# Placement of the adaptive-modulation reduction matmuls in the background generator schedule of the FFN and output projection

A Trainium2 kernel in Tile, reviewed for correctness before it was run.

## The reference

~~~python
import math
import jax, jax.numpy as jnp
from jax import lax
import numpy as np
D_MODEL = 1024
BATCH = 1
SEQ = 512
DEPTH = 2
CHUNK = 64
Q_BLOCK = 128
D_MIX = D_MODEL
SSD_WIDTH = D_MIX // 2
SSD_HEAD_DIM = 64
SSD_HEADS = SSD_WIDTH // SSD_HEAD_DIM
SSD_GROUPS = 2
SSD_HPG = SSD_HEADS // SSD_GROUPS
SSD_STATE = 128
SSD_CONV = 4
SSD_CONV_DIM = SSD_WIDTH + 2 * SSD_GROUPS * SSD_STATE
SSD_IN = SSD_WIDTH + SSD_CONV_DIM + SSD_HEADS
FOX_WIDTH = D_MIX // 4
FOX_HEAD_DIM = 64
FOX_HEADS = FOX_WIDTH // FOX_HEAD_DIM
FOX_IN = 3 * FOX_WIDTH + FOX_HEADS
SCONV_WIDTH = D_MIX - SSD_WIDTH - FOX_WIDTH
SCONV_K = 3
SCONV_IN = 3 * SCONV_WIDTH
D_IN_PROJ = SSD_IN + FOX_IN + SCONV_IN
D_FF = 2816
ALPHA = (2 * DEPTH) ** 0.25
BETA = (8 * DEPTH) ** -0.25
LN_EPS = 1e-5
RMS_EPS = 1e-5
N_SUB = 3
kernel_name = "hybrid_ssd_fox_shortconv_macaron_deepnorm_adaln"
def layer_norm(x, g, b):
    xf = x.astype(jnp.float32)
    mu = jnp.mean(xf, axis=-1, keepdims=True)
    var = jnp.mean(jnp.square(xf - mu), axis=-1, keepdims=True)
    return ((xf - mu) * lax.rsqrt(var + LN_EPS) * g + b).astype(x.dtype)
def causal_depthwise_conv(x, w, b=None):
    k_w, ch = w.shape
    y = lax.conv_general_dilated(
        x, w[:, None, :], window_strides=(1,), padding=[(k_w - 1, 0)],
        dimension_numbers=("NWC", "WIO", "NWC"), feature_group_count=ch)
    return y if b is None else y + b
def swiglu_ffn(h, w_in, w_out):
    gate, up = jnp.split(h @ w_in, 2, axis=-1)
    return (jax.nn.silu(gate) * up) @ w_out
def segsum(a):
    t = a.shape[-1]
    cs = jnp.cumsum(a, axis=-1)
    diff = cs[..., :, None] - cs[..., None, :]
    mask = jnp.tril(jnp.ones((t, t), dtype=bool))
    return jnp.where(mask, diff, -jnp.inf)
def ssd_chunked_scan(xdt, a, bm, cm):
    b, seq, g, e, p = xdt.shape
    n = bm.shape[-1]
    nc = seq // CHUNK
    xdt = xdt.reshape(b, nc, CHUNK, g, e, p)
    bm = bm.reshape(b, nc, CHUNK, g, n)
    cm = cm.reshape(b, nc, CHUNK, g, n)
    a = jnp.transpose(a.reshape(b, nc, CHUNK, g, e), (0, 3, 4, 1, 2))
    a_cs = jnp.cumsum(a, axis=-1)
    l_mat = jnp.exp(segsum(a))
    cb = jnp.einsum("bclgn,bcsgn->bgcls", cm, bm)
    y_diag = jnp.einsum("bgcls,bgecls,bcsgep->bclgep", cb, l_mat, xdt)
    decay_states = jnp.exp(a_cs[..., -1:] - a_cs)
    states = jnp.einsum("bclgn,bgecl,bclgep->bcgepn", bm, decay_states, xdt)
    chunk_a = jnp.pad(a_cs[..., -1], ((0, 0), (0, 0), (0, 0), (1, 0)))
    decay_chunk = jnp.exp(segsum(chunk_a))
    states = jnp.concatenate([jnp.zeros_like(states[:, :1]), states], axis=1)
    states_in = jnp.einsum("bgezc,bcgepn->bzgepn", decay_chunk, states)[:, :-1]
    y_off = jnp.einsum("bclgn,bcgepn,bgecl->bclgep", cm, states_in, jnp.exp(a_cs))
    return (y_diag + y_off).reshape(b, seq, g, e, p)
def mamba2_group(proj, conv_w, conv_b, dt_bias, a_log, d_skip, norm_g):
    b, seq, _ = proj.shape
    z, xbc, dt_raw = jnp.split(proj, [SSD_WIDTH, SSD_WIDTH + SSD_CONV_DIM], axis=-1)
    xbc = jax.nn.silu(causal_depthwise_conv(xbc, conv_w, conv_b))
    xs, bm, cm = jnp.split(xbc, [SSD_WIDTH, SSD_WIDTH + SSD_GROUPS * SSD_STATE], axis=-1)
    xs = xs.astype(jnp.float32).reshape(b, seq, SSD_GROUPS, SSD_HPG, SSD_HEAD_DIM)
    bm = bm.astype(jnp.float32).reshape(b, seq, SSD_GROUPS, SSD_STATE)
    cm = cm.astype(jnp.float32).reshape(b, seq, SSD_GROUPS, SSD_STATE)
    dt = jax.nn.softplus(dt_raw.astype(jnp.float32) + dt_bias.astype(jnp.float32))
    dt = dt.reshape(b, seq, SSD_GROUPS, SSD_HPG)
    a_head = -jnp.exp(a_log.astype(jnp.float32)).reshape(SSD_GROUPS, SSD_HPG)
    y = ssd_chunked_scan(xs * dt[..., None], dt * a_head, bm, cm)
    y = y + d_skip.astype(jnp.float32).reshape(SSD_GROUPS, SSD_HPG)[:, :, None] * xs
    y = y.reshape(b, seq, SSD_WIDTH) * jax.nn.silu(z.astype(jnp.float32))
    yg = y.reshape(b, seq, SSD_GROUPS, SSD_WIDTH // SSD_GROUPS)
    yg = yg * lax.rsqrt(jnp.mean(jnp.square(yg), axis=-1, keepdims=True) + RMS_EPS)
    return (yg.reshape(b, seq, SSD_WIDTH) * norm_g).astype(proj.dtype)
def fox_group(proj, f_bias):
    b, seq, _ = proj.shape
    q, k, v, f = jnp.split(proj, [FOX_WIDTH, 2 * FOX_WIDTH, 3 * FOX_WIDTH], axis=-1)
    q = q.reshape(b, seq, FOX_HEADS, FOX_HEAD_DIM)
    k = k.reshape(b, seq, FOX_HEADS, FOX_HEAD_DIM)
    v = v.reshape(b, seq, FOX_HEADS, FOX_HEAD_DIM)
    log_f = jax.nn.log_sigmoid(f.astype(jnp.float32) + f_bias.astype(jnp.float32))
    cum_f = jnp.transpose(jnp.cumsum(log_f, axis=1), (0, 2, 1))
    scale = FOX_HEAD_DIM ** -0.5
    outs = []
    for i in range(seq // Q_BLOCK):
        q0, end = i * Q_BLOCK, (i + 1) * Q_BLOCK
        s = jnp.einsum("bqhd,bkhd->bhqk", q[:, q0:end], k[:, :end]).astype(jnp.float32) * scale
        s = s + cum_f[:, :, q0:end, None] - cum_f[:, :, None, :end]
        mask = jnp.arange(q0, end)[:, None] >= jnp.arange(end)[None, :]
        prob = jax.nn.softmax(jnp.where(mask, s, -jnp.inf), axis=-1)
        outs.append(jnp.einsum("bhqk,bkhd->bqhd", prob.astype(v.dtype), v[:, :end]))
    return jnp.concatenate(outs, axis=1).reshape(b, seq, FOX_WIDTH)
def shortconv_group(proj, conv_w):
    bg, cg, xin = jnp.split(proj, 3, axis=-1)
    return bg * causal_depthwise_conv(cg * xin, conv_w)
def modulate(x, shift, scale):
    return x * (1.0 + scale) + shift
def setup_inputs(seed: int = 0) -> dict:
    key = jax.random.key(seed)
    ks = jax.random.split(key, 24)
    def nrm(k, shape, s):
        return jax.random.normal(k, shape, jnp.float32) * s
    dt0 = jnp.exp(jax.random.uniform(ks[12], (DEPTH, SSD_HEADS), jnp.float32,
                                     minval=math.log(1e-3), maxval=math.log(1e-1)))
    return {
        "x": nrm(ks[0], (BATCH, SEQ, D_MODEL), 1.0),
        "c": nrm(ks[1], (BATCH, D_MODEL), 1.0),
        "ln_in_g": 1.0 + nrm(ks[2], (D_MODEL,), 0.01),
        "ln_in_b": nrm(ks[3], (D_MODEL,), 0.01),
        "ada_w": nrm(ks[4], (DEPTH, D_MODEL, N_SUB * 3 * D_MODEL), 0.5 * D_MODEL ** -0.5),
        "ada_b": nrm(ks[5], (DEPTH, N_SUB * 3 * D_MODEL), 0.01),
        "ffn1_w_in": nrm(ks[6], (DEPTH, D_MODEL, 2 * D_FF), D_MODEL ** -0.5),
        "ffn1_w_out": nrm(ks[7], (DEPTH, D_FF, D_MODEL), BETA * D_FF ** -0.5),
        "mix_w_in": nrm(ks[8], (DEPTH, D_MODEL, D_IN_PROJ), D_MODEL ** -0.5),
        "mix_w_out": nrm(ks[9], (DEPTH, D_MIX, D_MODEL), BETA * D_MIX ** -0.5),
        "ssd_conv_w": nrm(ks[10], (DEPTH, SSD_CONV, SSD_CONV_DIM), SSD_CONV ** -0.5),
        "ssd_conv_b": nrm(ks[11], (DEPTH, SSD_CONV_DIM), 0.01),
        "ssd_dt_bias": dt0 + jnp.log(-jnp.expm1(-dt0)),
        "ssd_a_log": jnp.log(jax.random.uniform(ks[13], (DEPTH, SSD_HEADS), jnp.float32,
                                                 minval=1.0, maxval=16.0)),
        "ssd_d": 1.0 + nrm(ks[14], (DEPTH, SSD_HEADS), 0.01),
        "ssd_norm_g": 1.0 + nrm(ks[15], (DEPTH, SSD_WIDTH), 0.01),
        "fox_f_bias": jax.random.uniform(ks[16], (DEPTH, FOX_HEADS), jnp.float32,
                                         minval=1.0, maxval=5.0),
        "sconv_w": nrm(ks[17], (DEPTH, SCONV_K, SCONV_WIDTH), SCONV_K ** -0.5),
        "ffn2_w_in": nrm(ks[18], (DEPTH, D_MODEL, 2 * D_FF), D_MODEL ** -0.5),
        "ffn2_w_out": nrm(ks[19], (DEPTH, D_FF, D_MODEL), BETA * D_FF ** -0.5),
        "ln_g": 1.0 + nrm(ks[20], (DEPTH, N_SUB, D_MODEL), 0.01),
        "ln_b": nrm(ks[21], (DEPTH, N_SUB, D_MODEL), 0.01),
    }
def reference(x, c, ln_in_g, ln_in_b, ada_w, ada_b, ffn1_w_in, ffn1_w_out,
              mix_w_in, mix_w_out, ssd_conv_w, ssd_conv_b, ssd_dt_bias, ssd_a_log,
              ssd_d, ssd_norm_g, fox_f_bias, sconv_w, ffn2_w_in, ffn2_w_out,
              ln_g, ln_b):
    b = x.shape[0]
    x = layer_norm(x, ln_in_g, ln_in_b)
    c_act = jax.nn.silu(c)
    for l in range(DEPTH):
        mod = (c_act @ ada_w[l] + ada_b[l]).reshape(b, N_SUB, 3, 1, D_MODEL)
        h = modulate(x, mod[:, 0, 0], mod[:, 0, 1])
        y = swiglu_ffn(h, ffn1_w_in[l], ffn1_w_out[l])
        x = layer_norm(ALPHA * x + 0.5 * mod[:, 0, 2] * y, ln_g[l, 0], ln_b[l, 0])
        h = modulate(x, mod[:, 1, 0], mod[:, 1, 1])
        proj = h @ mix_w_in[l]
        p_ssd, p_fox, p_sc = jnp.split(proj, [SSD_IN, SSD_IN + FOX_IN], axis=-1)
        y_ssd = mamba2_group(p_ssd, ssd_conv_w[l], ssd_conv_b[l], ssd_dt_bias[l],
                             ssd_a_log[l], ssd_d[l], ssd_norm_g[l])
        y_fox = fox_group(p_fox, fox_f_bias[l])
        y_sc = shortconv_group(p_sc, sconv_w[l])
        y = jnp.concatenate([y_ssd, y_fox, y_sc], axis=-1) @ mix_w_out[l]
        x = layer_norm(ALPHA * x + mod[:, 1, 2] * y, ln_g[l, 1], ln_b[l, 1])
        h = modulate(x, mod[:, 2, 0], mod[:, 2, 1])
        y = swiglu_ffn(h, ffn2_w_in[l], ffn2_w_out[l])
        x = layer_norm(ALPHA * x + 0.5 * mod[:, 2, 2] * y, ln_g[l, 2], ln_b[l, 2])
    return x
_first_inputs = setup_inputs
def setup_inputs(seed=0):
    import zlib
    import numpy as np
    out = dict(_first_inputs(seed))
    spreads = {}
    factors = {'ln_in_g': 22.481,
     'ln_in_b': 24.184,
     'ada_b': 8.0,
     'ssd_conv_b': 8.0,
     'ssd_a_log': 7.722,
     'ssd_d': 50.471,
     'ssd_norm_g': 52.766,
     'fox_f_bias': 22.672}
    for name, (base, spread) in spreads.items():
        noise = np.random.default_rng([zlib.crc32(name.encode()), seed]).standard_normal(out[name].shape)
        drawn = base * np.exp(spread * noise) if base else spread * noise
        out[name] = __import__('jax').numpy.asarray(drawn.astype(out[name].dtype))
    for name, factor in factors.items():
        out[name] = (out[name] * factor).astype(out[name].dtype)
    return out
_narrow_inputs = setup_inputs
def setup_inputs(seed=0):
    out = dict(_narrow_inputs(seed))
    wider = {'ssd_dt_bias': 4.27,
     'ssd_a_log': 12.0,
     'ssd_d': 3.34,
     'ssd_norm_g': 3.77,
     'fox_f_bias': 12.0}
    for name, times in wider.items():
        mean = out[name].mean()
        out[name] = (mean + times * (out[name] - mean)).astype(out[name].dtype)
    return out
_drawn_inputs = setup_inputs
def setup_inputs(seed=0):
    import zlib
    import numpy as np
    out = dict(_drawn_inputs(seed))
    spreads = {}
    factors = {}
    for name, (base, spread) in spreads.items():
        noise = np.random.default_rng([zlib.crc32(name.encode()), seed]).standard_normal(out[name].shape)
        drawn = base * np.exp(spread * noise) if base else spread * noise
        out[name] = __import__('jax').numpy.asarray(drawn.astype(out[name].dtype))
    for name, factor in factors.items():
        out[name] = (out[name] * factor).astype(out[name].dtype)
    return out
~~~

## The kernel before

This version passed the check below.

Parts that the change does not touch are left out, as marked.

~~~python
from contextlib import ExitStack
import concourse.bass as bass
import concourse.tile as tile
from concourse import mybir
from concourse._compat import with_exitstack
from concourse.masks import make_identity
F32 = mybir.dt.float32
F32R = mybir.dt.float32r
BF16 = mybir.dt.bfloat16
AF = mybir.ActivationFunctionType
ALU = mybir.AluOpType
AX = mybir.AxisListType
P = 128
D = 1024
T = 512
NT = T // P
KD = D // P
DFF = 2816
NPAIR = DFF // 256
DEPTH = 2
ALPHA = (2 * DEPTH) ** 0.25
LN_EPS = 1e-5
RMS_EPS = 1e-5
NEG = -1.0e30
NLONG = 28
NTMP = 9
NW = 6
PAD_W = 16
POS = 1
BPOS = 2
TICK = object()
CR = (2.7, 1.3)
WSZ = 1024
C_Z, C_XS, C_B, C_C, C_DT = 0, 512, 1024, 1280, 1536
C_Q, C_K, C_V, C_F = 1544, 1800, 2056, 2312
C_SB, C_SC, C_SX = 2316, 2572, 2828
class InOrder:
    def __init__(self, tc, eng):
        self.tc, self.eng, self.prev, self.on = tc, eng, None, False
    def __getattr__(self, name):
        f = getattr(self.eng, name)
        def call(*a, **k):
            ins = f(*a, **k)
            if self.on:
                if self.prev is not None:
                    issue_after(self.tc, ins, self.prev)
                self.prev = ins
            return ins
        return call
def issue_after(tc, ins, prev):
    tc.add_manual_dep(ins.ins, prev.ins.name,
                      mybir.DependencyInfo(mybir.DependencyClass.NoSync, mybir.DependencyReason.DATA),
                      reason="issue order")
@with_exitstack
def trunk(ctx, tc, x, c, ln_in_g, ln_in_b, ada_w, ada_b, ffn1_w_in, ffn1_w_out,
          mix_w_in, mix_w_out, ssd_conv_w, ssd_conv_b, ssd_dt_bias, ssd_a_log,
          ssd_d, ssd_norm_g, fox_f_bias, sconv_w, ffn2_w_in, ffn2_w_out,
          ln_g, ln_b, out):
    nc = tc.nc
    pool, sp = nc.gpsimd, nc.sync
    pe, dve, act = (InOrder(tc, e) for e in (nc.tensor, nc.vector, nc.scalar))
    const = ctx.enter_context(tc.tile_pool(name="const", bufs=1))
    def shift(name, words):
        ctx.enter_context(tc.tile_pool(name=name, bufs=1)).tile([P, words], F32, name=name)
    shift("pad0", PAD_W)
    rawp = ctx.enter_context(tc.tile_pool(name="rawp", bufs=2))
    adap = ctx.enter_context(tc.tile_pool(name="adap", bufs=2))
    whp = ctx.enter_context(tc.tile_pool(name="whp", bufs=NW))
    wlp = ctx.enter_context(tc.tile_pool(name="wlp", bufs=NW))
    lp = ctx.enter_context(tc.tile_pool(name="lp", bufs=NLONG))
    tp = ctx.enter_context(tc.tile_pool(name="tp", bufs=NTMP))
    hp = ctx.enter_context(tc.tile_pool(name="hp", bufs=1))
    sm = ctx.enter_context(tc.tile_pool(name="sm", bufs=3))
    psa = ctx.enter_context(tc.tile_pool(name="psa", bufs=4, space=bass.MemoryType.PSUM))
    psb = ctx.enter_context(tc.tile_pool(name="psb", bufs=4, space=bass.MemoryType.PSUM))
    def pa(shape, name):
        return psa.tile(shape, F32, tag="a", name=name)
    def pb(shape, name):
        return psb.tile(shape, F32, tag="b", name=name)
    def slot(shape, dt, name):
        return lp.tile(shape, dt, tag="s", name=name)
    def tmp(shape, name, dt=F32):
        return tp.tile(shape, dt, tag="t", name=name)
    def mm3(ps, lh, ll, rh, rl, first, last):
        pe.matmul(ps, ll, rh, start=first, stop=False)
        pe.matmul(ps, lh, rl, start=False, stop=False)
        mm_last[0] = pe.matmul(ps, lh, rh, start=False, stop=last)
    mm_last = [None]
    def after(ins, prev):
        if prev is not None:
            issue_after(tc, ins, prev)
    ident = const.tile([P, P], F32, name="ident")
    make_identity(nc, ident)
    ones = const.tile([P, P], F32, name="ones")
    pool.memset(ones, 1.0)
    mhalf = const.tile([P, 2], F32, name="mhalf")
    pool.memset(mhalf, -0.5)
    cT = const.tile([P, KD], F32, name="cT")
    xt = [const.tile([P, D], F32, name=f"x{t}") for t in range(NT)]
    def load_x(t):
        sp.dma_start(xt[t], x[0, t * P:(t + 1) * P, :])
    R_CW, R_CB, R_SW, R_NG, NROW = 72, 104, 112, 118, 122
    vT = [const.tile([P, NROW], F32, name=f"vT{l}") for l in range(DEPTH)]
    lnT = const.tile([P, 96], F32, name="lnT")
    firstT = const.tile([P, 32], F32, name="firstT")
    def rows_v(l):
        rows = slot([NROW, P], F32, f"rows{l}")
        act.dma_start(rows[0:72, :], ada_b[l].rearrange("(r p) -> r p", p=P))
        act.dma_start(rows[R_CW:R_CB, :], ssd_conv_w[l].rearrange("k (c p) -> (k c) p", p=P))
        act.dma_start(rows[R_CB:R_SW, :], ssd_conv_b[l].rearrange("(c p) -> c p", p=P))
        act.dma_start(rows[R_SW:R_NG, :], sconv_w[l].rearrange("k (c p) -> (k c) p", p=P))
# ... lines 112 to 129 left out
    identb = const.tile([P, P], BF16, name="identb")
    onesr = const.tile([P, P], F32R, name="onesr")
    upper = const.tile([P, P], F32, name="upper")
    slowr = const.tile([P, P], F32R, name="slowr")
    slow = const.tile([P, P], F32, name="slow")
    qb = const.tile([P, 2, 2, P], F32R, name="qb")
    negmb = const.tile([P, P], BF16, name="negmb")
    sgn12 = const.tile([P, 12], F32, name="sgn12")
# ... lines 138 to 158 left out
    def small_loads(l):
        b = const.tile([P, 12], F32, name=f"bias12{l}")
        sp.dma_start(b[:, 0:4], fox_f_bias[l].partition_broadcast(P))
        sp.dma_start(b[:, 4:12], ssd_dt_bias[l].partition_broadcast(P))
        bias12.append(b)
        na = const.tile([P, 12], F32, name=f"na12{l}")
        sp.dma_start(na[:, 4:12], ssd_a_log[l].partition_broadcast(P))
        pool.memset(na[:, 0:4], -1.0)
        na12.append(na)
        d = const.tile([P, 8], F32, name=f"dbc{l}")
        sp.dma_start(d, ssd_d[l].partition_broadcast(P))
        dbc.append(d)
    def neg_a():
        for na in na12:
            e = act.activation(na[:, 4:12], na[:, 4:12], AF.Exp)
            after(e, act_last[0])
            act_last[0] = e
            dve.tensor_scalar(na[:, 4:12], na[:, 4:12], -1.0, None, op0=ALU.mult)
    gates = {}
    aff = {}
    modA = [None] * 7
    modB = [None] * 7
    ln_done = [None]
    def ada_acc(l, col):
        w = ada_w[l].rearrange("(p k) f -> p k f", k=KD)
        acc = [slot([P, 512], F32, f"acc{l}_{col}_{h}") for h in range(2)]
        for k in range(KD):
            raw = adap.tile([P, D], F32, tag="ra", name=f"ra{l}_{col}_{k}")
            sp.dma_start(raw, w[:, k, col:col + D])
            for h in range(2):
                rk = raw[:, h * 512:(h + 1) * 512]
                if k == 0:
                    after(dve.tensor_scalar(acc[h], rk, cT[:, 0:1], None, op0=ALU.mult), ln_done[0])
                else:
                    dve.scalar_tensor_tensor(acc[h], rk, cT[:, k:k + 1], acc[h],
                                             op0=ALU.mult, op1=ALU.add)
            yield acc
        yield TICK
        yield acc
    def acc_split(acc):
        parts = []
        los = adap.tile([P, 2, 512], F32R, tag="ra", name="gl")
        for h in range(2):
            hi, lo = tmp([P, 512], "gh", F32R), los[:, h]
            act.activation(hi, acc[h], AF.Copy)
            dve.tensor_tensor(lo, acc[h], hi.bitcast(F32), ALU.subtract)
            parts.append((hi, lo))
        return parts
    def acc_sum(ps, hi, lo):
        pe.matmul(ps, onesr, hi, start=True, stop=False)
        pe.matmul(ps, onesr, lo, start=False, stop=True)
    def new_mod(s):
        modA[s] = const.tile([P, KD], F32, name=f"modA{s}")
        modB[s] = const.tile([P, KD], F32, name=f"modB{s}")
    def mod_finish(s, a, b, psc, pss):
        l, j = divmod(s, 3)
        if s == 0:
            shift, scale, g, be = (firstT[:, r + a:r + b] for r in (0, 8, 16, 24))
        else:
            r = j * 24
            shift, scale = vT[l][:, r + a:r + b], vT[l][:, r + 8 + a:r + 8 + b]
            r = 8 * (s - 1)
            g, be = lnT[:, r + a:r + b], lnT[:, 48 + r + a:48 + r + b]
        sc, sh = modA[s][:, a:b], modB[s][:, a:b]
        mt = sm.tile([P, KD], F32, tag="mtmp", name="mtmp", bufs=2)[:, a:b]
        dve.scalar_tensor_tensor(sc, psc, 1.0, scale, op0=ALU.add, op1=ALU.add)
        dve.tensor_tensor(sh, pss, shift, ALU.add)
        dve.tensor_tensor(mt, sc, be, ALU.mult)
        dve.tensor_tensor(sh, sh, mt, ALU.add)
        dve.tensor_tensor(sc, sc, g, ALU.mult)
    def ada_ss(s):
        l, j = divmod(s, 3)
        new_mod(s)
        pres = []
        for which in (1, 0):
            acc = None
            for a in ada_acc(l, (j * 3 + which) * D):
                acc = acc if a is TICK else a
                yield a
            sums = sm.tile([P, KD], F32, tag=f"sums{which}", name=f"sums{which}", bufs=1)
            parts = acc_split(acc)
            yield TICK
            for h in range(2):
                ps = pb([P, 4, P], f"pm{s}_{which}_{h}")
                acc_sum(ps, *parts[h])
                dg = tmp([P, 4, P], "dg")
                dve.tensor_tensor(dg, ps, ident[:, None, :].to_broadcast([P, 4, P]), ALU.mult)
                dve.tensor_reduce(sums[:, h * 4:h * 4 + 4], dg, axis=AX.X, op=ALU.add)
            pres.append(sums)
        mod_finish(s, 0, KD, *pres)
    FIRST = ((0, 4), (4, 3), (7, 1))
    def ada_first(part, which):
        w = ada_w[0].rearrange("(p k) f -> p k f", k=KD)
        kk, nk = FIRST[part]
        n, nb = nk * P, (2, 1, 4)[part]
        c0 = which * D + kk * P
        raws = []
        for k in range(0, KD, nb):
            if part > 0:
                raw = slot([P, nb, n], F32, f"rf{part}_{which}_{k}")
            else:
                raw = (wlp, whp)[which].tile([P, nb, n], F32, tag=("wl", "wh")[which], name=f"rf{part}_{which}_{k}")
            sp.dma_start(raw, w[:, k:k + nb, c0:c0 + n])
            raws += [raw[:, i, :] for i in range(nb)]
        return raws
    def sum_first(part, raws):
        n = FIRST[part][1] * P
        acc = [None, None]
        for which in (1, 0):
            r = raws[(1 - which) * KD:(2 - which) * KD]
            a = acc[which] = tmp([P, n], f"af{part}_{which}")
            for k in range(KD):
                if k == 0:
                    dve.tensor_scalar(a, r[0], cT[:, 0:1], None, op0=ALU.mult)
                else:
                    dve.scalar_tensor_tensor(a, r[k], cT[:, k:k + 1], a, op0=ALU.mult, op1=ALU.add)
                yield acc
    def mod_first(part, acc):
        kk, nk = FIRST[part]
        ps = pb([P, 2, nk], f"pmf{part}")
        for which in (1, 0):
            for j in range(nk):
                pe.matmul(ps[:, which, j:j + 1], acc[which][:, j * P:(j + 1) * P], ones[:, 0:1],
                          start=True, stop=True)
        return lambda: mod_finish(0, kk, kk + nk, ps[:, 1], ps[:, 0])
    def ada_gate(s):
        l, j = divmod(s, 3)
        col = (j * 3 + 2) * D
        gate = [slot([P, 512], F32, f"gate{s}_{h}") for h in range(2)]
        for h in range(2):
            sp.dma_start(gate[h], ada_b[l, col + h * 512:col + h * 512 + 512].partition_broadcast(P))
        acc = None
        for a in ada_acc(l, col):
            acc = acc if a is TICK else a
            yield a
        parts = acc_split(acc)
        yield TICK
        for h in range(2):
            ps = pb([P, 512], f"pg{s}_{h}")
            acc_sum(ps, *parts[h])
            dve.tensor_tensor(gate[h], ps, gate[h], ALU.add)
        gates[s] = gate
    def ln_vectors(s):
        g, b = (ln_in_g, ln_in_b) if s == 0 else (ln_g[(s - 1) // 3, (s - 1) % 3], ln_b[(s - 1) // 3, (s - 1) % 3])
        for n, v in (("g", g), ("b", b)):
            for h in range(2):
                a = slot([P, 512], F32, f"ln{n}{s}_{h}")
                act.dma_start(a, v[h * 512:(h + 1) * 512].partition_broadcast(P))
                aff[s, n, h] = a
    pending = []
    credit = [0.0, 0.0]
    def begin(*gens):
        pending.extend(gens)
        credit[0] = 0.0
        credit[1] = len(pending) and CR[0] if len(gens) > 2 else CR[1]
    def tick():
        credit[0] += credit[1]
        while pending and credit[0] >= 1:
            try:
                if next(pending[0]) is TICK:
                    break
                credit[0] -= 1
            except StopIteration:
                pending.pop(0)
    def drain():
        while pending:
            try:
                next(pending[0])
            except StopIteration:
                pending.pop(0)
    def load(w, c0, r0, k, n, name):
        raw = rawp.tile([P, 2048], F32, tag="raw", name="r" + name)
        v = raw[:, :k * n].rearrange("p (k f) -> p k f", f=n)
        sp.dma_start(v, w[r0:r0 + k * P, c0:c0 + n].rearrange("(k p) f -> p k f", p=P))
        return v
    last = [None]
    def split(v, name, prev=None):
        a, b = v.shape[1], v.shape[2]
        wh = whp.tile([P, WSZ], F32R, tag="wh", name="h" + name)[:, :a * b].rearrange("p (a b) -> p a b", b=b)
        wl = wlp.tile([P, WSZ], F32R, tag="wl", name="l" + name)[:, :a * b].rearrange("p (a b) -> p a b", b=b)
        after(act.activation(wh, v, AF.Copy), last[0])
        after(dve.tensor_tensor(wl, v, wh.bitcast(F32), ALU.subtract), prev)
        return wh, wl
    def cols_unit(w, c0, name, prev=None):
        v = load(w, c0, 0, KD, 256, name)
        return [split(v[:, :, j * P:(j + 1) * P], f"{name}_{j}", prev) for j in range(2)]
    def rows_unit(w, r0, c0, nk, name, prev=None):
        v = load(w, c0, r0, nk, 512, name)
        return [split(v[:, 2 * j:2 * j + 2, :], f"{name}_{j}", prev) for j in range(nk // 2)]
    hT = [None, None]
    def new_hT(s):
        hT[0] = hp.tile([P, KD, T], F32R, tag="hh", name=f"hh{s}")
        hT[1] = hp.tile([P, KD, T], F32R, tag="hl", name=f"hl{s}")
    def ln_stat(t, h, st, piece=None):
        n = 2 * 512 // st.shape[1]
        for i in range(h * 512 // n, (h + 1) * 512 // n):
            if piece is None or i % 2 == piece:
                dve.bn_stats(st[:, i, :], xt[t][:, i * n:(i + 1) * n])
    def new_st(t, n=2):
        return sm.tile([P, n, 6], F32, tag=f"st{t}", name=f"st{t}", bufs=1)
    def ln_mr(st):
        mv = sm.tile([P, 2], F32, tag="mv", name="mv")
        dve.bn_aggr(mv, st)
        ve = sm.tile([P, 1], F32, tag="ve", name="ve")
        dve.tensor_scalar(ve, mv[:, 1:2], LN_EPS, None, op0=ALU.add)
        rs = sm.tile([P, 1], F32, tag="rs", name="rs")
        pool.tensor_tensor(rs, ve, mhalf[:, 0:1], ALU.pow)
        return mv[:, 0:1], rs
    def finish(t, st):
        mu, rs = ln_mr(st)
        prev = None
        for h in range(2):
            hs = slice(h * 512, (h + 1) * 512)
            xh = xt[t][:, hs]
            after(dve.scalar_tensor_tensor(xh, xh, mu, aff[6, "g", h], op0=ALU.subtract, op1=ALU.mult), prev)
            prev = dve.scalar_tensor_tensor(xh, xh, rs, aff[6, "b", h], op0=ALU.mult, op1=ALU.add)
            sp.dma_start(out[0, t * P:(t + 1) * P, hs], xh)
    def ln_norm(t, st):
        mu, rs = ln_mr(st)
        dve.tensor_scalar(xt[t], xt[t], mu, rs, op0=ALU.subtract, op1=ALU.mult)
    last_tile = [None]
    def modulate(s, t, qq=(0, 1), prev=None):
        ts = slice(t * P, (t + 1) * P)
        for q in qq:
            qs = slice(q * 4, q * 4 + 4)
            ps = pb([P, 4, P], f"ptr{s}_{t}_{q}")
            for k in range(4):
                kk = q * 4 + k
                tr = pe.transpose(ps[:, k, :], xt[t][:, kk * P:(kk + 1) * P], ident)
                if k == 0:
                    after(tr, prev)
            hf = tmp([P, 4, P], f"hf{s}_{t}_{q}")
            for k in range(4):
                kk = q * 4 + k
                act.activation(hf[:, k, :], ps[:, k, :], AF.Identity,
                               scale=modA[s][:, kk:kk + 1], bias=modB[s][:, kk:kk + 1])
            act.activation(hT[0][:, qs, ts], hf, AF.Copy)
            ln_done[0] = dve.tensor_tensor(hT[1][:, qs, ts], hf, hT[0][:, qs, ts].bitcast(F32), ALU.subtract)
    def transpose_first(kk):
        ps = pb([P, T], f"ptr0_{kk}")
        for t in range(NT):
            pe.transpose(ps[:, t * P:(t + 1) * P], xt[t][:, kk * P:(kk + 1) * P], ident)
        return ps
    def modulate_first(kk, ps):
        hf = tmp([P, T], f"hf0_{kk}")
        act.activation(hf, ps, AF.Identity, scale=modA[0][:, kk:kk + 1], bias=modB[0][:, kk:kk + 1])
        act_last[0] = act.activation(hT[0][:, kk, :], hf, AF.Copy)
        yield
        ln_done[0] = dve.tensor_tensor(hT[1][:, kk, :], hf, hT[0][:, kk, :].bitcast(F32), ALU.subtract)
    act_last = [None]
    st0 = [new_st(t) for t in range(NT)]
    def ln_in(t):
        ln_stat(t, 0, st0[t])
        yield
        ln_stat(t, 1, st0[t])
        mu, rs = ln_mr(st0[t])
        yield
        nb = sm.tile([P, 1], F32, tag="nb", name="nb")
        dve.scalar_tensor_tensor(nb, mu, -1.0, rs, op0=ALU.mult, op1=ALU.mult)
        act.activation(xt[t], xt[t], AF.Identity, scale=rs, bias=nb)
        yield
    def start():
        for e in (pe, dve, act):
# ... lines 422 to 436 left out
        sums = [sum_first(part, r) for part, r in enumerate(raws)]
        acc = [None] * len(FIRST)
        def go(part, n):
            for _ in range(n):
                acc[part] = next(sums[part])
        units, banks, trs = [[], [], []], [], {}
        def lo(which, j):
            units[which].append(split(v[which][:, :, j * P:(j + 1) * P], f"{("i0_0_0", "i0_0_1", "i0_1_0")[which]}_{j}"))
        def mod(kk, *between):
            m = modulate_first(kk, trs[kk])
            next(m)
            for f in between:
                f()
            for _ in m:
                pass
        def products(k, whiches=(0, 1)):
            for which in whiches:
                for j in range(2):
                    wh, wl = units[which][j]
                    mm3(banks[which][j], wh[:, k, :], wl[:, k, :],
                        hT[0][:, k, :], hT[1][:, k, :], k == 0, k == KD - 1)
        def transposes(*kks):
# ... lines 459 to 462 left out
        lns = [ln_in(t) for t in range(NT)]
        order = [(0, 2), (1, 1), (0, 1), (1, 1), (2, 1), (1, 1)]
        for t, n in order:
            for _ in range(n):
                next(lns[t])
        columns(firstT, rf)
        order = [(2, 1), (3, 1), (2, 1), (3, 1)]
        for t, n in order:
            for _ in range(n):
                next(lns[t])
        fin()
        next(lns[3])
        for which in range(2):
            banks.append([pa([P, T], f"pf0_0_{which}_{j}") for j in range(2)])
        transposes(0, 1, 2)
        go(1, 4)
# ... lines 479 to 487 left out
        transposes(4)
        mod(3, lambda: go(1, 1))
        products(2, (0,))
        transposes(5)
        products(3, (0,))
        lo(1, 0)
        lo(1, 1)
        products(0, (1,))
        products(1, (1,))
        products(2, (1,))
        go(1, 8)
        fin = mod_first(1, acc[1])
        products(3, (1,))
        go(2, 4)
        fin()
        transposes(6)
        mod(4, lambda: go(2, 3))
        products(4)
        mod(5, lambda: go(2, 2))
        products(5)
        mod(6, lambda: go(2, 2))
        transposes(7)
        go(2, 5)
        fin = mod_first(2, acc[2])
        fin()
        products(6)
        mod(7)
        lo(2, 0)
        lo(2, 1)
        products(7)
        for e in (pe, dve, act):
            e.on = False
        last[0] = act_last[0]
        return banks, units[2]
    def x_affine(s, eng):
        ln_vectors(s)
        for t in range(NT):
            for h in range(2):
                xh = xt[t][:, h * 512:(h + 1) * 512]
                eng.tensor_tensor(xh, xh, aff[s, "g", h], ALU.mult)
                eng.tensor_tensor(xh, xh, aff[s, "b", h], ALU.add)
    def fold(s, ps, t, h, first, half, a=0, b=512):
        hs = slice(h * 512 + a, h * 512 + b)
        gy = tmp([P, 512], "gy")[:, a:b]
        ps, gate = ps[:, a:b], gates[s][h][:, a:b]
        if half:
            dve.scalar_tensor_tensor(gy, ps, 0.5, gate, op0=ALU.mult, op1=ALU.mult)
        else:
            dve.tensor_tensor(gy, ps, gate, ALU.mult)
        if first:
            dve.scalar_tensor_tensor(xt[t][:, hs], xt[t][:, hs], ALPHA, gy,
                                     op0=ALU.mult, op1=ALU.add)
        else:
            dve.tensor_tensor(xt[t][:, hs], xt[t][:, hs], gy, ALU.add)
    def by_token(ah, al):
        return lambda t: (ah[:, t * P:(t + 1) * P], al[:, t * P:(t + 1) * P])
    def ffn(s, w_in, w_out):
        for gi, grp in enumerate((range(0, 6), range(6, NPAIR))):
            acts = []
            for jp in grp:
                units, banks = [], []
                for which in range(2):
                    if s > 0 or jp > 0:
                        units.append(next_unit if (s, jp, which) == (0, 1, 0) else cols_unit(w_in, which * DFF + jp * 256, f"i{s}_{jp}_{which}", ln_done[0] if s > 0 and jp == 1 else None))
                        banks.append([pa([P, T], f"pf{s}_{jp}_{which}_{j}") for j in range(2)])
                    tick()
                if s == 0 and jp == 0:
                    banks, order = first_banks, []
                elif jp == 0:
                    order = [(0, KD, a, a + 256, j, which) for a in (0, 256) for which in range(2) for j in range(2)]
                else:
                    order = [(0, KD, 0, T, j, which) for j in range(2) for which in range(2)]
                for i, (ka, kb, a, b, j, which) in enumerate(order):
                    wh, wl = units[which][j]
                    for k in range(ka, kb):
                        mm3(banks[which][j][:, a:b], wh[:, k, :], wl[:, k, :],
                            hT[0][:, k, a:b], hT[1][:, k, a:b], k == 0, k == KD - 1)
                    if jp == 0 and i == POS:
                        last_tile[0](mm_last[0])
                for j in range(2):
                    sg = tmp([P, T], "sg")
                    act.activation(sg, banks[0][j], AF.Silu)
                    af = tmp([P, T], "af")
                    dve.tensor_tensor(af, sg, banks[1][j], ALU.mult)
                    ah = slot([P, T], F32R, f"ah{s}_{jp}_{j}")
                    al = slot([P, T], F32R, f"al{s}_{jp}_{j}")
                    act_last[0] = act.activation(ah, af, AF.Copy)
                    dve.tensor_tensor(al, af, ah.bitcast(F32), ALU.subtract)
                    acts.append(by_token(ah, al))
                if jp == 1:
                    x_affine(s, pool)
                    if s == 0:
                        masks()
                        rows = [(vT[0], rows_v(0)), (vT[1], rows_v(1)), (lnT, rows_ln())]
                        small_loads(0)
                        small_loads(1)
                if s == 0 and jp == 3:
                    for r in rows:
                        columns(*r)
                    neg_a()
            last = gi == 1
            if last:
                if s == 5:
                    ln_vectors(6)
            out_proj(s, w_out, grp[0] * 256, acts, True, not last, last)
    def out_proj(s, w_out, r0, acts, half, first, last):
        n = len(acts)
        end = (s, NT - 1) if s == 5 and last else None
        st = [new_st(t, 4 if end == (s, t) else 2) for t in range(NT)] if last else None
        if last and s < 5:
            new_hT(s + 1)
        for h in range(2):
            ws = []
            for a in range(0, n, 4):
                for wh, wl in rows_unit(w_out, r0 + a * P, h * 512, min(4, n - a), f"o{s}_{r0}_{h}_{a}"):
                    ws += [(wh[:, k, :], wl[:, k, :]) for k in range(2)]
                tick()
            banks = [(pa, pb)[h]([P, 512], f"po{s}_{r0}_{h}_{t}") for t in range(NT)]
            def go(ks, ps, t, a=0, b=512):
                for k in ks:
                    mm3(ps[:, a:b], *acts[k](t), *(w[:, a:b] for w in ws[k]), k == 0, k == n - 1)
            nhead = n if not (last and h == 1) else max(0, n - 10)
            for k in range(nhead):
                for t in range(NT):
                    go((k,), banks[t], t)
            for t in range(NT):
                if h == 1 and end == (s, t):
                    for piece in range(2):
                        a, b = piece * 256, piece * 256 + 256
                        ps = banks[t] if piece == 0 else pa([P, 512], f"po{s}_last")
                        go(range(n), ps, t, a, b)
                        fold(s, ps, t, h, first, half, a, b)
                        ln_stat(t, h, st[t], piece)
                else:
                    go(range(nhead, n), banks[t], t)
                    fold(s, banks[t], t, h, first, half)
                    if last:
                        ln_stat(t, h, st[t])
                if last and h == 1:
                    if s == 5:
                        finish(t, st[t])
                        continue
                    ln_norm(t, st[t])
                    if t == 0:
                        drain()
                    if t > 0:
                        modulate(s + 1, t - 1)
            if last and h == 1 and s < 5:
                last_tile[0] = lambda prev: modulate(s + 1, NT - 1, prev=prev)
    def mixer(s, l):
        w_in, w_out = mix_w_in[l], mix_w_out[l]
        def feat(c0, name, epi, halves=False, between=None):
            us = cols_unit(w_in, c0, name)
            banks = [pa([P, T], f"pj{name}_{j}") for j in range(2)]
            for (a, b) in (((0, 256), (256, 512)) if halves else ((0, 512),)):
                for j in range(2):
                    wh, wl = us[j]
                    for k in range(KD):
                        mm3(banks[j][:, a:b], wh[:, k, :], wl[:, k, :],
                            hT[0][:, k, a:b], hT[1][:, k, a:b], k == 0, k == KD - 1)
                    if between is not None and (a > 0) * 2 + j == BPOS:
                        between(mm_last[0])
            for j in range(2):
                epi(j, banks[j])
        v_l = vT[l]
        def conv_silu(ci, dst):
            def epi(j, ps):
                cc = ci + j
                w = lambda k: v_l[:, R_CW + k * 8 + cc:R_CW + k * 8 + cc + 1]
                acc = slot([P, T], F32, f"cv{s}_{cc}")
                act.activation(acc, ps, AF.Identity, scale=w(3), bias=v_l[:, R_CB + cc:R_CB + cc + 1])
                for sh in (1, 2, 3):
                    dve.scalar_tensor_tensor(acc[:, sh:], ps[:, :T - sh], w(3 - sh), acc[:, sh:],
                                             op0=ALU.mult, op1=ALU.add)
                silus.append(act.activation(acc, acc, AF.Silu))
                after(silus[-1], exp_done)
                dst[cc] = acc
            return epi
        xbc = {}
        silus = []
        v0 = sm.tile([P, NT, 12], F32, tag="v0", name="v0", bufs=1)
        us = []
        for u, (k0, nk) in enumerate(((0, 3), (3, 3), (6, 2))):
            raw = rawp.tile([P, 2048], F32, tag="raw", name=f"rm{s}v{u}")
            v = raw[:, 0:nk * 268].rearrange("p (k f) -> p k f", f=268)
            rs = slice(k0 * P, (k0 + nk) * P)
            sp.dma_start(v[:, :, 0:260], w_in[rs, C_V:C_V + 260].rearrange("(k p) f -> p k f", p=P))
            sp.dma_start(v[:, :, 260:268], w_in[rs, C_DT:C_DT + 8].rearrange("(k p) f -> p k f", p=P))
            us.append(split(v, f"m{s}v{u}"))
        vv = []
        for t in range(NT):
            ts = slice(t * P, (t + 1) * P)
            ps = pa([P, 268], f"pv{s}_{t}")
            for k in range(KD):
                wh, wl = us[k // 3]
                mm3(ps, hT[0][:, k, ts], hT[1][:, k, ts], wh[:, k % 3, :], wl[:, k % 3, :],
                    k == 0, k == KD - 1)
            if t == 1:
                last_tile[0](mm_last[0])
            dve.tensor_tensor(v0[:, t, :], ps[:, 256:268], bias12[l], ALU.add)
            if t % 2 == 0:
                vv.append([slot([P, 2, 256], F32R, f"v{n}{s}_{t}") for n in "hl"])
            vh, vl = (v_[:, t % 2, :] for v_ in vv[-1])
            act.activation(vh, ps[:, 0:256], AF.Copy)
            dve.tensor_tensor(vl, ps[:, 0:256], vh.bitcast(F32), ALU.subtract)
        def s48(name):
            return sm.tile([P, NT, 12], F32, tag=name, name=name, bufs=1)
# ... lines 695 to 716 left out
        def decays(prev):
# ... lines 718 to 723 left out
            edec = sm.tile([P, 3, NT, 8], F32, tag="edec", name="edec", bufs=1)
            exp_done = act.activation(edec, psc, AF.Exp)
            psf = pb([P, NT, 4], f"pcf{s}")
            pe.matmul(psf, upper, a12[:, :, 0:4], start=True, stop=False)
            for j in range(1, NT):
                pe.matmul(psf[:, j:, :], ones, a12[:, 0:NT - j, 0:4], start=False, stop=j == NT - 1)
            cf = tmp([P, NT, P], "cf")
            pool.memset(cf, 0.0)
# ... lines 732 to 757 left out
        for t in range(NT):
# ... lines 759 to 762 left out
            if t % 2 == 0:
                xp = adap.tile([P, 2, 8, 64], F32, tag="ra", name=f"xdt{s}_{t}")
# ... lines 765 to 840 left out
        def ssd_out(i):
            y = xd[i].rearrange("p h d -> p (h d)")
            dve.tensor_tensor(y, y, zs[i], ALU.mult)
            ss = sm.tile([P, 2], F32, tag="ss", name="ss")
# ... lines 845 to 849 left out
            rs = sm.tile([P, 2], F32, tag="rs2", name="rs2")
# ... lines 851 to 881 left out
        def attn(i):
# ... lines 883 to 892 left out
            def scores(h):
                m = max(n, 256)
                ps = pb([P, T], f"pS{s}_{i}_{h}")
                pe.matmul(ps[:, :m], qa[:, h // 2, h % 2, :], kA[h][:, :m], start=True, stop=False)
                pe.matmul(ps[:, :m], qb[:, h // 2, h % 2, :], kB[h][:, :m], start=False, stop=False)
                pe.matmul(ps[:, i * P:n], identb, negmb, start=False, stop=True)
                mx = sm.tile([P, 1], F32, tag="mx", name="mx")
                dve.reduce_max(mx, ps[:, :n], axis=AX.X)
                dve.tensor_scalar(mx, mx, -1.0, None, op0=ALU.mult)
                prob = tmp([P, T], "prob")
                sum_ = sm.tile([P, 1], F32, tag="sme", name="sme")
# ... lines 904 to 907 left out
            def values(pr):
                for j0 in range(0, i + 1, 2):
                    js = range(j0, min(j0 + 2, i + 1))
                    ps = pb([P, 2, 2, P], f"pPT{s}_{i}_{pr}_{j0}")
                    for j in js:
                        for p in range(2):
                            pe.transpose(ps[:, j - j0, p, :], probs[2 * pr + p][:, j * P:(j + 1) * P], ident)
                    pth, ptl = (tmp([P, 2, 2, P], f"pt{n}", F32R)[:, :len(js)] for n in "hl")
                    ps = ps[:, :len(js)]
                    act.activation(pth, ps, AF.Copy)
                    dve.tensor_tensor(ptl, ps, pth.bitcast(F32), ALU.subtract)
# ... lines 919 to 983 left out
        acts += [by_token(*g) for g in gT]
        out_proj(s, w_out, 0, acts, False, True, True)
    first_banks, next_unit = start()
    for s in range(6):
# ... lines 988 to 996 left out
_INS = ['x', 'c', 'ln_in_g', 'ln_in_b', 'ada_w', 'ada_b', 'ffn1_w_in', 'ffn1_w_out',
# ... lines 998 to 1000 left out
_OUTS = [((1, 512, 1024), 'float32')]
def kernel(**inputs):
# ... lines 1003 to 1006 left out
    from concourse.bass_utils import run_bass_kernel_spmd as _run
    nc = _bacc.Bacc("TRN2", target_bir_lowering=False, num_devices=1)
    arrays, args = {}, []
    for name in _INS:
        a = _np.ascontiguousarray(inputs[name])
        arrays[f"in_{name}_dram"] = a
        args.append(nc.dram_tensor(f"in_{name}_dram", a.shape, _mybir.dt.from_np(a.dtype), kind="ExternalInput").ap())
    for i, (shape, dtype) in enumerate(_OUTS):
        dt = _mybir.dt.from_np(_np.dtype(dtype))
        args.append(nc.dram_tensor(f"out_{i}_dram", shape, dt, kind="ExternalOutput").ap())
    with _tile.TileContext(nc) as tc:
        trunk(tc, *args)
    r = _run(nc, [arrays], core_ids=[0])
    got = tuple(r.results[0][f"out_{i}_dram"] for i in range(len(_OUTS)))
    return got[0]
~~~

## The change

The background generators that build gates and modulation vectors used to stop after splitting the accumulated weights into high and low parts, and summed across partitions on the next `tick()`. The change marks that stop with `LATE` and adds `resume()`, called partway through the FFN matmuls and after the first contraction step of `out_proj`. The ones-matmuls then enter the TensorE stream where their operands should be ready and other matmuls cover them. An extra `TICK` after the first half of `ada_ss` keeps the next weight stream from starting inside `resume()`.

~~~diff
--- before.py
+++ after.py
@@ -28,8 +28,9 @@
 PAD_W = 16
 POS = 1
 BPOS = 2
 TICK = object()
+LATE = object()
 CR = (2.7, 1.3)
 WSZ = 1024
 C_Z, C_XS, C_B, C_C, C_DT = 0, 512, 1024, 1280, 1536
 C_Q, C_K, C_V, C_F = 1544, 1800, 2056, 2312
@@ -236,16 +237,18 @@
                 acc = acc if a is TICK else a
                 yield a
             sums = sm.tile([P, KD], F32, tag=f"sums{which}", name=f"sums{which}", bufs=1)
             parts = acc_split(acc)
-            yield TICK
+            yield LATE
             for h in range(2):
                 ps = pb([P, 4, P], f"pm{s}_{which}_{h}")
                 acc_sum(ps, *parts[h])
                 dg = tmp([P, 4, P], "dg")
                 dve.tensor_tensor(dg, ps, ident[:, None, :].to_broadcast([P, 4, P]), ALU.mult)
                 dve.tensor_reduce(sums[:, h * 4:h * 4 + 4], dg, axis=AX.X, op=ALU.add)
             pres.append(sums)
+            if which:
+                yield TICK
         mod_finish(s, 0, KD, *pres)
     FIRST = ((0, 4), (4, 3), (7, 1))
     def ada_first(part, which):
         w = ada_w[0].rearrange("(p k) f -> p k f", k=KD)
@@ -291,9 +294,9 @@
         for a in ada_acc(l, col):
             acc = acc if a is TICK else a
             yield a
         parts = acc_split(acc)
-        yield TICK
+        yield LATE
         for h in range(2):
             ps = pb([P, 512], f"pg{s}_{h}")
             acc_sum(ps, *parts[h])
             dve.tensor_tensor(gate[h], ps, gate[h], ALU.add)
@@ -310,15 +313,26 @@
     def begin(*gens):
         pending.extend(gens)
         credit[0] = 0.0
         credit[1] = len(pending) and CR[0] if len(gens) > 2 else CR[1]
+    late = [False]
     def tick():
         credit[0] += credit[1]
+        late[0] = False
         while pending and credit[0] >= 1:
             try:
-                if next(pending[0]) is TICK:
+                got = next(pending[0])
+                late[0] = got is LATE
+                if got is TICK or got is LATE:
                     break
                 credit[0] -= 1
+            except StopIteration:
+                pending.pop(0)
+    def resume():
+        if late[0]:
+            late[0] = False
+            try:
+                next(pending[0])
             except StopIteration:
                 pending.pop(0)
     def drain():
         while pending:
@@ -563,8 +577,10 @@
                         mm3(banks[which][j][:, a:b], wh[:, k, :], wl[:, k, :],
                             hT[0][:, k, a:b], hT[1][:, k, a:b], k == 0, k == KD - 1)
                     if jp == 0 and i == POS:
                         last_tile[0](mm_last[0])
+                    if i == len(order) // 2 - 1:
+                        resume()
                 for j in range(2):
                     sg = tmp([P, T], "sg")
                     act.activation(sg, banks[0][j], AF.Silu)
                     af = tmp([P, T], "af")
@@ -609,8 +625,10 @@
             nhead = n if not (last and h == 1) else max(0, n - 10)
             for k in range(nhead):
                 for t in range(NT):
                     go((k,), banks[t], t)
+                if k == 0 and h == 0:
+                    resume()
             for t in range(NT):
                 if h == 1 and end == (s, t):
                     for piece in range(2):
                         a, b = piece * 256, piece * 256 + 256
~~~

## The check

The check is the build for the chip, then a run in the instruction-level simulator with its race detector on. The run must end, and the outputs must be finite and agree with the reference within bounds. The ways it can end:

A. it passes
B. a data race: two accesses to the same memory (SBUF, PSUM or DRAM) that nothing orders, a PSUM bank conflict among them
C. a semaphore race: a wait that different increments can meet, or an increment or clear that is not ordered with a wait and can change what the wait sees
D. deadlock or hang: instructions wait on each other for ever, whether the build finds the cycle, the simulator stops, or the run times out
E. NaN or inf turns up in an output or on the way
F. wrong values: finite, but they differ from the reference by more than the check allows
G. a read of memory that was never written or still holds another tile's data, or an access out of bounds
H. the build refuses the kernel: no space, an operand or instruction that the hardware rules do not allow, or a check of the builder such as low-precision accumulation
I. the chip stops the program with an error

## The review, before the run

**Generator protocol.** `tick()` clears `late[0]`, sets it only when the last yielded object is `LATE`, and breaks there. `resume()` advances once.
- From `ada_ss` with which=1, `resume()` runs the sums and stops at the new `TICK`.
- From which=0 it runs `mod_finish`, catches `StopIteration` and pops.
- From `ada_gate` it sets `gates[s]` and pops.
- The consumer loop `acc = acc if a is TICK else a` never sees `LATE`, because `ada_ss` and `ada_gate` yield it themselves, outside `ada_acc`.

**Stale flag.** A `LATE` reached on an h=1 tick leaves `late[0]` true across `drain()`, which can empty `pending`. A later `resume()` would then hit `pending[0]` on an empty list. Both call sites trace a `tick()` first: two per `jp` in `ffn`, and one per `rows_unit` in `out_proj`. That tick clears the flag. Safe.

**Pace.** At rate 1.3, a gate's eight chunks end at tick 7, and that tick also takes the `TICK`. Tick 8 reaches `LATE`. Ticks 7 and 8 belong to jp=3, so the sum lands in jp=3, well before the first `fold` reads `gates[s]`. When `resume()` takes the new `TICK`, it costs no credit, so the following ticks trace the same chunks as before. When no `resume()` follows, the unspent credit lets the next tick catch up.

**Modulation inputs in stage 0.** `mod_finish(1)` reads `vT[0]` and `lnT`, which `columns(*r)` fills at the end of jp=3. Moving `mod_finish` earlier could cross that line.
- With `ada_gate(0)` first at rate 2.7, the gate reaches `LATE` at tick 5.
- which=1 of `ada_ss(1)` reaches `LATE` at tick 8, so its sums move into jp=3. Those sums need only `cT`, `onesr` and `ident`.
- which=0 reaches `LATE` at tick 11, and `mod_finish(1)` is traced at tick 12, in jp=5, after the columns.
- If `ada_ss(1)` were first, the extra `TICK` and `resume()` would put `mod_finish(1)` inside jp=3, before the columns.

The `begin` calls are in omitted lines. The gate is the first result consumed, so gate-first is the natural order. This deserves the least trust.

**lp slots.** Group 0 holds 6×4 = 24 activation tiles, a gate takes 2 and an accumulator 2, which is exactly `NLONG` = 28. If the next gate starts at tick 12, the last activations of jp=5 wait for its accumulator. `acc_split` frees that accumulator without needing a later `lp` slot. The tag's write order is unchanged: accumulators are traced on the same ticks, except that a which=0 accumulator of `ada_ss` whose preceding which=1 sums are run by a `tick()` starts one tick later, with no other `lp` tile written in between.

**tp slots.** In one FFN trip the new order is gh, gh, dg, dg, sg, af, sg, af: 8 against 9 buffers. Each is freed by work that itself writes no later tile of the tag, except `sg`, whose reader writes `af`; 8 against 9 leaves room for that. The gh pair is now freed earlier.

**adap slots.** The order raw…, `gl`, raw… is unchanged. `gl` is released by the earlier matmuls.

**PSUM.** FFN outputs occupy the four `psa` banks. `pm`/`pg` use `psb`, which `ffn` otherwise needs only for transposes. In `out_proj`, `resume()` is limited to `h == 0`, where outputs are in `psa`. It therefore cannot place `pm`/`pg` between the four h=1 `psb` allocations and their folds. The Trainium skill's PSUM page says a start matmul clears written-bits across its whole bank; `pm` and `pg` own their banks, so inserting them between open FFN or projection groups clears nothing foreign.

**Order and races.** Tile derives dependencies from the accesses: ACT writes hi, DVE writes lo, TensorE reads both, DVE reads PSUM. Manual edges point only to instructions traced earlier, so they form no cycle by themselves. The jp=0 half point (i=3) comes after `last_tile` (i=1), and `LATE` cannot arise within the first two ticks anyway. With `order` empty in stage 0, jp=0, no `resume()` runs.

**Numerics, shapes, dtypes.** The same instructions and operands are used, and only their place in the trace moves. `sums0`/`sums1` have separate tags and are read by `mod_finish` before reuse.

Chances: A 87%, B 1%, C 1%, D 4%, E 0.5%, F 1%, G 4%, H 1%, I 0.5%.

Forecast: A.

## The result

The version passed the check.

## An earlier try

An earlier version of this change deadlocked:

~~~text
DeadlockException: Deadlock detected!
Tile pm2_1_0_1807 (needed by I-1808, InstMatmult from kernel.py::44) is waiting for a slot of tag 'b' of pool 'psb' (bufs=4); all of that tag's slots are held by po0_0_1_0_1791, po0_0_1_1_1792, po0_0_1_2_1793, po0_0_1_3_1794.
Tile pf0_7_0_0_2143 (needed by I-2183, InstMatmult from kernel.py::44) is waiting for a slot of tag 'a' of pool 'psa' (bufs=4); all of that tag's slots are held by pf0_6_0_0_1973, pf0_6_0_1_1974, pf0_6_1_0_2011, pf0_6_1_1_2012.
Tile hi0_8_1_0_2309 (needed by I-2311, InstActivation from kernel.py::44) is waiting for a slot of tag 'wh' of pool 'whp' (bufs=6); all of that tag's slots are held by hi0_7_0_0_2135, hi0_7_0_1_2139, hi0_7_1_0_2155, hi0_7_1_1_2159, hi0_8_0_0_2297, hi0_8_0_1_2301.
Tile ri0_9_1_2443 (needed by I-2444, InstDMACopy from kernel.py::346) is waiting for a slot of tag 'raw' of pool 'rawp' (bufs=2); all of that tag's slots are held by ri0_8_1_2307, ri0_9_0_2431.
If the tiles on a line above must be live at the same time, raise bufs= for their tag or give some of them another tag.
  line 1035, in kernel: with _tile.TileContext(nc) as tc:
~~~

From that version to this one:

~~~diff
--- before.py
+++ after.py
@@ -620,19 +620,19 @@
                 tick()
             banks = [(pa, pb)[h]([P, 512], f"po{s}_{r0}_{h}_{t}") for t in range(NT)]
             def go(ks, ps, t, a=0, b=512):
                 for k in ks:
                     mm3(ps[:, a:b], *acts[k](t), *(w[:, a:b] for w in ws[k]), k == 0, k == n - 1)
             nhead = n if not (last and h == 1) else max(0, n - 10)
             for k in range(nhead):
                 for t in range(NT):
                     go((k,), banks[t], t)
-                if k == 0:
+                if k == 0 and h == 0:
                     resume()
             for t in range(NT):
                 if h == 1 and end == (s, t):
                     for piece in range(2):
                         a, b = piece * 256, piece * 256 + 256
                         ps = banks[t] if piece == 0 else pa([P, 512], f"po{s}_last")
                         go(range(n), ps, t, a, b)
                         fold(s, ps, t, h, first, half, a, b)
                         ln_stat(t, h, st[t], piece)
~~~

## Which parts matter

Each of these was run through the same check:

- the change without its part at lines 240 to 240 (from `yield TICK`) of the kernel before: passed the check
- the change without its part at lines 248 to 248 (from `mod_finish(s, 0, KD, *pres)`) of the kernel before: passed the check

## Why

**The earlier try decides the riskiest place.** `out_proj` takes its outputs from `(pa, pb)[h](...)`. With h=1 that is four tiles of tag 'b', and `psb` has `bufs=4`, so there is no spare slot.

Code order in the failing version:
1. `po0_0_1_0` to `po0_0_1_3` (s=0, r0=0, h=1) are first written by `go((k,), banks[t], t)` at k=0.
2. `resume()` then traces `acc_sum`, which first writes `pm2_1_0`, and after it the first write of `dg`.
3. The remaining k steps and the four `fold` calls come later. `fold` is what frees the po tiles.

The waiter is `pm2_1_0`. The holders are the four po tiles, which are freed only by code traced after the waiter.

**How the cycle closes.** The message shows 'wh' held only by `hi0_7` and `hi0_8` tiles. The h=1 projection weights came earlier in that tag and are gone, so the h=1 matmuls had been scheduled. What remained was `fold`.

`fold` writes `gy = tmp(...)`, and `dg = tmp(...)` is of the same tag 't' and comes earlier in code. First writes of a tag keep code order, so `gy` waits for `dg`. `dg` reads `pm2_1_0`, which waits for a po tile, which waits for `gy`. The 't' links are derived from the code, because the message names neither tile. The waits on 'a', 'wh' and 'raw' fit work that piled up behind: `sg`, also of tag 't', is what starts freeing the `pf0_6` banks.

**Why `k == 0 and h == 0` is enough.** With h=0 the open outputs are in `psa`. Tag 'b' is then held only by tiles whose readers come earlier in code, as far as printed. So `pm` or `pg` gets a slot, `dg` or the gate add reads it, and the h=1 tiles follow.

A `LATE` reached on the last h=1 tick is not resumed there. When `last` is false, the next `tick()` clears `late[0]` and runs the sums itself, after the folds. When `last` is true and s < 5, `drain()` runs them at t=0, after the first fold and with nhead too small or zero for all four h=1 tiles to stand unread there unless n exceeds 10. Both places were in use before the change.

**FFN call.** `resume()` stands at `i == len(order) // 2 - 1`, with the projection groups in 'a'. At s>0, jp=0 that is i=3, after `last_tile` at i=1. The transposes there use 'b', but their `hf` tiles are traced before `dg`, so their release does not wait for it. `sg` and `af` come after `dg`, and `dg` needs none of them.

**PSUM written-bits.** The Trainium skill's PSUM page says a starting matmul clears bits over its whole bank. `pm` and `pg` fill their own bank, so an open `pf` or `po` group keeps its bits.

**Protocol.** Every `resume()` follows a `tick()` that resets `late[0]`, so `pending[0]` exists whenever the flag is true.

**Parts left out.**
- Keeping `yield TICK` at line 240 passed: the `ada_ss` sums are then run by `tick()` as before.
- Dropping `if which: yield TICK` passed too. `resume()` may then run on into the first chunk of the next accumulation, so this line is not needed for the check.

**Not settled.** The `begin` calls are left out, so the order of generators is not shown. The pass shows no bad read of `vT` or `lnT` in this build. Other generator orders, and reverting only the `ada_gate` part, were not run. Whether the change saves time is not shown.

## On a chip

The pass says nothing about whether the moved reduction matmuls really fill idle TensorE time on a chip; nothing shown measures that. That the inserted starting matmuls do not disturb open accumulation groups rests on the Trainium skill's PSUM page, which describes clearing per bank and quadrant, and on the code giving `pm` and `pg` their own banks.

## The review in hindsight

The forecast was right. The deciding step was the PSUM paragraph: `resume()` is limited to `h == 0`, so it "cannot place `pm`/`pg` between the four h=1 `psb` allocations and their folds". The earlier try failed in exactly that place.

One weakness is real. The review gave the least trust to the order of `mod_finish(1)` and `columns`, which the printed lines do leave open; the place where the earlier try failed was `out_proj`, which the review cleared correctly. It did not say how a misplaced sum would close a cycle. Its tag-'t' count covered only an FFN trip, and the link from `dg` to `fold`'s `gy` in `out_proj` was not worked out. Its guess about generator order could not be checked from the printed lines.

The stale-flag argument and the tick counts at both rates agree with the code.

## What to carry to other kernels

When background work is moved into the middle of a matmul loop, list the tags it first writes and ask which tiles hold those slots at that point, and whether the code that frees them comes before or after. A pool with exactly as many slots as open accumulators has no room for an insertion until one of them is read out. Follow the release through shared scratch tags too: a scratch tile of the inserted work can stand ahead of the scratch tile that the release needs.
